# A change to a kernel

A Trainium2 kernel in Tile. Each change is traced through the code before it is run; then its result is given, and at the end why.

## The inputs

From the reference program:

~~~python
D_MODEL = 1024
BATCH = 1
SEQ = 512
DEPTH = 1
CHUNK = 64
Q_BLOCK = 128
FOX_HEADS = 8
FOX_HEAD_DIM = 64
FOX_WIDTH = FOX_HEADS * FOX_HEAD_DIM
MLSTM_HEADS = 4
MLSTM_INNER = D_MODEL
MLSTM_V_DIM = MLSTM_INNER // MLSTM_HEADS
MLSTM_QK_DIM = MLSTM_V_DIM // 2
CONV_WIDTH = 4
D_FF = -(-(8 * D_MODEL) // (3 * 256)) * 256
FOX_FORGET_BIAS = 3.0
MLSTM_FORGET_BIAS = 3.0
LN_EPS = 1e-5
IN_SPLITS = (FOX_WIDTH, FOX_WIDTH, FOX_WIDTH, FOX_HEADS,
             MLSTM_INNER, MLSTM_INNER, MLSTM_HEADS, MLSTM_HEADS, MLSTM_INNER,
             D_MODEL, D_MODEL)
D_IN = sum(IN_SPLITS)
kernel_name = "hybrid_fox_mlstm_adaln_deepnorm_block"
_first_inputs = setup_inputs
_narrow_inputs = setup_inputs
~~~

The reference program's inputs, by name, type and shape:

~~~text
x: float32 [1, 512, 1024]
c: float32 [1, 1024]
w_ada: float32 [1, 1024, 6144]
b_ada: float32 [1, 6144]
w_in: float32 [1, 1024, 6672]
b_in: float32 [1, 6672]
conv_w: float32 [1, 4, 1024]
conv_b: float32 [1, 1024]
w_mq: float32 [1, 4, 256, 128]
w_mk: float32 [1, 4, 256, 128]
mh_norm_g: float32 [1, 1024]
w_pa: float32 [1, 512, 1024]
w_pb: float32 [1, 1024, 1024]
w_out: float32 [1, 1024, 1024]
ln1_g: float32 [1, 1024]
ln1_b: float32 [1, 1024]
w_ffn_in: float32 [1, 1024, 5632]
w_ffn_down: float32 [1, 2816, 1024]
ln2_g: float32 [1, 1024]
ln2_b: float32 [1, 1024]
~~~

## The kernel

This version passes the check below. Parts that the changes do not touch are left out, as marked.

~~~python
import math
from contextlib import ExitStack
import concourse.bass as bass
import concourse.tile as tile
from concourse import bass_utils, mybir
from concourse._compat import with_exitstack
F32 = mybir.dt.float32
F32R = mybir.dt.float32r
BF16 = mybir.dt.bfloat16
AF = mybir.ActivationFunctionType
ALU = mybir.AluOpType
PSUM = bass.MemoryType.PSUM
DRAM = bass.MemoryType.DRAM
P = 128
D = 1024
S = 512
KT = 8
TB = 4
DFF = 2816
FT = DFF // P
NH = 8
MH = 4
QK_OFF = {"fq": 0, "fk": 512, "mu": 1544, "mo": 3600, "ga": 4624, "gb": 5648}
FM_BIAS = {"fq": 0, "fk": 4, "mu": 8, "mo": 16, "ga": 24, "gb": 32}
GV = 528
GVH = 264
EPS = 1e-5
ALPHA = 2.0 ** 0.25
NEG = -1.0e30
CW = 1056
CS = 1088
VW = TB * 258
START = [("mu", 0), ("mu", 1), ("fq", 0), ("fk", 0), ("fq", 1), ("fk", 1)]
def plan():
    out = [("start", k) for k in range(KT)]
    out += [("gv", j) for j in range(4)]
    def mu(h):
        return [("mu", 2 * h), ("mu", 2 * h + 1)]
    def mvqk(h):
        return [("mv", 2 * h), ("mv", 2 * h + 1), ("mqk", h)]
    out += mvqk(0)
    out += [("fq", 2), ("fk", 2)]
    out += mu(1) + mvqk(1)
    out += [("fq", 3), ("fk", 3)]
    out += mu(2)
    out += [("mo", 0), ("mo", 1)]
    out += mu(3)
    out += [("mo", 2), ("mo", 3)]
    out += mvqk(2)
    out += [("mo", 4), ("mo", 5)]
    out += mvqk(3)
    out += [("mo", 6), ("mo", 7)]
    for f in range(8):
        out += [("ga", f), ("gb", f), ("pa", f)]
        if f > 0:
            out += [("pb", f - 1)]
    out += [("pb", 7)]
    out += [("wo", k) for k in range(KT)]
    for f in range(FT):
        out += [("fg", f), ("fu", f)]
    for q in range(4):
        out += [("dn", q * 6 + j) for j in range(6)]
    return out
def chunk_width(key):
    n, i = key
    if n == "start":
        return len(START) * P
    if n == "gv":
        return 2 * GV
    if n == "mqk":
        return 512
    if n == "pa":
        return 512
    if n == "dn" and i % 6 == 5:
        return 512
    return 1024
PLAN = plan()
POOL_LO = [("start", 0), ("fg", 0), ("fu", 0), ("fg", 1), ("fu", 1)]
@with_exitstack
def block_kernel(ctx, tc, x, c, wada, wpk, cols, gvb, mvb, lnp, out):
    nc = tc.nc
    V, A, G, T = nc.vector, nc.scalar, nc.gpsimd, nc.tensor
    const = ctx.enter_context(tc.tile_pool(name="const", bufs=1))
    dram = ctx.enter_context(tc.tile_pool(name="dram", bufs=1, space=DRAM))
    ident = const.tile([P, P], F32, name="ident")
    G.memset(ident, 0.0)
    G.affine_select(out=ident, in_=ident, pattern=[[-1, P]], compare_op=ALU.not_equal, fill=1.0, base=0, channel_multiplier=1)
    ones = const.tile([P, P], F32, name="ones")
    G.memset(ones, 1.0)
    mhalf = const.tile([P, 1], F32, name="mhalf")
    G.memset(mhalf, -0.5)
    colt = const.tile([P, cols.shape[1]], F32, name="colt")
    const.tile([P, 32], F32, name="padC")
# ... lines 94 to 98 left out
    halfc = const.tile([P, 48], F32, name="halfc")
    mods = const.tile([P, 48], F32, name="mods")
    sc2p = const.tile([P, 8], F32, name="sc2p")
    stp = ctx.enter_context(tc.tile_pool(name="stp", bufs=4))
    offs = {}
    o = 0
    for key in PLAN:
        offs[key] = o
        o += P * chunk_width(key)
    st = {"n": 0, "tiles": {}, "resident": {}}
    AHEAD = 3
    def w_off(key):
        if key[0] in ("gv", "mv") or key in (("fg", 0), ("fu", 0), ("fg", 1), ("fu", 1)):
            return 0
        return 16
    def emit_chunk(i):
        key = PLAN[i]
        w = chunk_width(key)
        if key in (("wo", 6), ("wo", 7)):
            raw = adap.tile([P, VW], F32, tag="adaw", name=f"raw{i}", bufs=2)
        else:
            raw = stp.tile([P, CW], F32, tag="raw", name=f"raw{i}", bufs=3)
        st["dma"] = nc.sync.dma_start(raw[:, :w], wpk[offs[key]:offs[key] + P * w].rearrange("(p w) -> p w", p=P))
        if key in st["resident"]:
            hi, lo = st["resident"][key]
        else:
            hi, lo = (stp.tile([P, CS], F32R, tag=t_, name=f"{t_}{i}")[:, w_off(key):w_off(key) + w] for t_ in ("whi", "wlo"))
        st["hi"] = A.copy(hi[:, :w], raw[:, :w])
        (G if key in POOL_LO else V).tensor_tensor(lo[:, :w], raw[:, :w], hi[:, :w].bitcast(F32), ALU.subtract)
        st["tiles"][key] = (hi, lo)
    def prefetch(key, ahead):
        i = PLAN.index(key)
        while st["n"] < min(len(PLAN), i + 1 + ahead):
            emit_chunk(st["n"])
            st["n"] += 1
    def get(key, ahead=AHEAD):
        prefetch(key, ahead)
        return st["tiles"].pop(key)
    def mm3(ps, lhs, rhs, first, last, pin=False):
        lh, ll = lhs
        rh, rl = rhs
        m = T.matmul(ps, lh, rh, start=first, stop=False)
        if pin:
            tc.keep_in_program_order(m)
        T.matmul(ps, lh, rl, start=False, stop=False)
        T.matmul(ps, ll, rh, start=False, stop=last)
    def split(hi, lo, src):
        A.copy(hi, src)
        V.tensor_tensor(lo, src, hi.bitcast(F32), ALU.subtract)
    small = ctx.enter_context(tc.tile_pool(name="small", bufs=4))
    small.tile([P, 32], F32, name="padS", bufs=1)
    def ln_stats(src):
        stt = small.tile([P, 2, 6], F32, tag="lnst", name="lnst")
        for h in range(2):
            V.bn_stats(stt[:, h, :], src[:, h * 512:(h + 1) * 512])
        return stt
    def ln_finish(stt):
        mv = small.tile([P, 2], F32, tag="lnmv", name="lnmv")
        V.bn_aggr(mv, stt)
        rs = small.tile([P, 1], F32, tag="lnrs", name="lnrs")
        V.tensor_scalar(rs, mv[:, 1:2], EPS, None, ALU.add)
        G.tensor_tensor(rs, rs, mhalf, ALU.pow)
        return mv[:, 0:1], rs
    def nmr(mu_, rs):
        t = small.tile([P, 1], F32, tag="nmr", name="nmr")
        V.tensor_scalar(t, mu_, rs, -1.0, ALU.mult, ALU.mult)
        return t
    def after(ins, prev):
        tc.add_manual_dep(ins.ins, prev.ins.name, mybir.DependencyInfo(mybir.DependencyClass.NoSync, mybir.DependencyReason.DATA), reason="issue order")
        return ins
    def scope(**kw):
        e = ExitStack()
        return e, e.enter_context(tc.tile_pool(**kw))
    h_s, hp = scope(name="hp", bufs=1)
    hhi = hp.tile([P, KT, S], F32R, name="hhi")
    hlo = hp.tile([P, KT, S], F32R, name="hlo")
    mix_s, mix = scope(name="mix", bufs=1, side="right")
    atthi = mix.tile([P, 4, S], F32R, name="atthi")
    attlo = mix.tile([P, 4, S], F32R, name="attlo")
    mix.tile([P, 16], F32, name="padM")
    ps = ctx.enter_context(tc.tile_pool(name="ps", bufs=2, space=PSUM))
    def acc_tile(name):
        return ps.tile([P, S], F32, tag="acc", name=name)
    def s_tile(name):
        return ps.tile([P, S], F32, tag="s", name=name)
    def tr_tile(name):
        return ps.tile([P, S], F32, tag="tr", name=name)
    def o_tile(name):
        return ps.tile([P, S], F32, tag="o", name=name)
    rot = {"i": 0}
    def acc2(name):
        rot["i"] += 1
        return (acc_tile, s_tile, o_tile)[rot["i"] % 3](name)
    cb = mix.tile([P, D], F32, name="cb")
    bg = {"e": 0}
    ada_s, adap = scope(name="ada", bufs=2)
    def ada_load():
        e = bg["e"]
        bg["e"] += 1
        pool = xs if e < 16 and e % 4 >= 2 else adap
        wt = pool.tile([P, VW], F32, tag="adaw", name=f"adaw{e}", bufs=2)[:, 0:D]
        tc.keep_in_program_order(nc.sync.dma_start(wt, wada[e]))
        return e, wt
    def ada_reduce(e, wt, pin=False):
        t = small.tile([P, 1], F32, tag="adas", name=f"adas{e}")
        r_ = V.tensor_tensor_reduce(wt, wt, cb, 1.0, 0.0, ALU.mult, ALU.add, t)
        if pin:
            tc.keep_in_program_order(r_)
        V.tensor_tensor(mods[:, e:e + 1], t, b_ada[:, e:e + 1], ALU.add)
    def ada_pair(*loads):
        t = small.tile([P, 2], F32, tag="adap", name=f"adap{loads[0][0]}", bufs=2)
        for j, (_, wt) in enumerate(loads):
            V.tensor_tensor_reduce(wt, wt, cb, 1.0, 0.0, ALU.mult, ALU.add, t[:, j:j + 1])
        e = loads[0][0]
        V.tensor_tensor(mods[:, e:e + 2], t, b_ada[:, e:e + 2], ALU.add)
    def ada_block():
        if bg["e"] < 48:
            ada_reduce(*ada_load())
# ... lines 217 to 219 left out
    def evac_fm(name, b, ps):
# ... lines 221 to 223 left out
        if name == "fq":
            for hh in range(2):
                own, oth = halves[hh], halves[1 - hh]
                th = fox.tile([P, S], F32R, tag=f"qh{hh}", name=f"qh{hh}_{b}")
                tl = fox.tile([P, S], F32R, tag=f"ql{hh}", name=f"ql{hh}_{b}")
                A.activation(th[own, :], ps[own, :], AF.Identity, bias=bias[own])
                V.scalar_tensor_tensor(tl[own, :], ps[own, :], bias[own], th[own, :].bitcast(F32), ALU.add, ALU.subtract)
                nc.gpsimd.dma_start(th[oth, :], th[own, :])
                nc.gpsimd.dma_start(tl[oth, :], tl[own, :])
                qs[2 * b + hh] = (th, tl)
        elif name == "fk":
            for hh in range(2):
                own, oth = halves[hh], halves[1 - hh]
                t = fox.tile([P, S], F32R, tag=f"k{hh}", name=f"k{hh}_{b}")
                A.activation(t[own, :], ps[own, :], AF.Identity, bias=bias[own])
                V.scalar_tensor_tensor(t[oth, :], ps[own, :], bias[own], t[own, :].bitcast(F32), ALU.add, ALU.subtract)
                ks[2 * b + hh] = t
        elif name == "mu":
            t = mla.tile([P, S + 3], F32, tag="mup", name=f"mup{b}", bufs=3)
# ... lines 243 to 245 left out
        elif name == "mo":
            if b < 2:
                t = mla.tile([P, S], F32, tag="mo", name=f"mo{b}")
            else:
                t = mlb.tile([P, S], F32, tag="mo", name=f"mo{b}", bufs=4)
            A.activation(t, ps, AF.Tanh, bias=halfc[:, bc:bc + 1], scale=0.5)
            V.tensor_scalar(t, t, 1.0, halfc[:, 40 + b:41 + b], ALU.add, ALU.mult)
            return t
    xs_s, xs = scope(name="xs", bufs=4)
    crow = xs.tile([1, D], F32, name="crow", bufs=1)
    nc.sync.dma_start(crow, c.rearrange("(a d) -> a d", a=1))
    xts = []
    for tb in range(TB):
        xt = xs.tile([P, D], F32, tag="xt", name=f"xt{tb}")
        tc.keep_in_program_order(nc.sync.dma_start(xt, x[tb * P:(tb + 1) * P, :]))
        xts.append(xt)
    aw = [ada_load(), ada_load()]
    tc.keep_in_program_order(nc.sync.dma_start(colt, cols))
    for hf in range(2):
        s_ = slice(hf * S, hf * S + S)
        pc = tr_tile(f"pc{hf}")
        T.matmul(pc, ones[0:1, :], crow[:, s_], start=True, stop=True)
        A.activation(cb[:, s_], pc, AF.Silu)
    G.tensor_scalar(b_ada[:, 0:16:2], b_ada[:, 0:16:2], 1.0, None, ALU.add)
    for tb in range(TB):
        xt = xts[tb]
        mv = small.tile([P, 2], F32, tag="lnmv", name=f"xmv{tb}")
        V.bn_aggr(mv, ln_stats(xt))
        rs = small.tile([P, 1], F32, tag="lnrs", name=f"xrs{tb}")
        G.tensor_scalar(rs, mv[:, 1:2], EPS, None, ALU.add)
        pw = G.tensor_tensor(rs, rs, mhalf, ALU.pow)
        nm = small.tile([P, 1], F32, tag="nmr", name=f"xnm{tb}")
        G.tensor_scalar(nm, mv[:, 0:1], rs, -1.0, ALU.mult, ALU.mult)
        tc.keep_in_program_order(A.activation(xt, xt, AF.Identity, bias=nm, scale=rs))
    accs = [(acc_tile, s_tile, o_tile)[i // 2](f"st_{n}{b}") for i, (n, b) in enumerate(START)]
    def xtr(k):
        pt = tr_tile(f"xtr{k}")
        for tb in range(TB):
            T.transpose(pt[:, tb * P:(tb + 1) * P], xts[tb][:, k * P:(k + 1) * P], ident)
        return pt
    ada_pair(*aw)
    pts = [xtr(0)]
    for k in range(KT):
        if k > 0:
            ada_pair(ada_load(), ada_load())
        hi, lo = get(("start", k), ahead=0)
        if k + 1 < KT:
            pts.append(xtr(k + 1))
        pt = pts[k]
        sc, sh = mods[:, 2 * k:2 * k + 1], mods[:, 2 * k + 1:2 * k + 2]
        A.activation(hhi[:, k, :], pt, AF.Identity, bias=sh, scale=sc)
        ht = xs.tile([P, S], F32, tag="ht", name=f"ht{k}", bufs=2)
        A.activation(ht, pt, AF.Identity, bias=sh, scale=sc)
        V.tensor_tensor(hlo[:, k, :], ht, hhi[:, k, :].bitcast(F32), ALU.subtract)
        prefetch(("start", k), 1 if k < KT - 1 else 3)
        for i in range(len(START)):
            s_ = slice(i * P, (i + 1) * P)
            mm3(accs[i], (hi[:, s_], lo[:, s_]), (hhi[:, k, :], hlo[:, k, :]), k == 0, k == KT - 1)
    V.tensor_scalar(halfc[:, 0:40], b_in, 0.5, None, ALU.mult)
    V.tensor_scalar(halfc[:, 40:48], mh_g, 0.5, None, ALU.mult)
    xs_s.close()
    mla_s, mla = scope(name="mla", bufs=2)
    fox_s, fox = scope(name="fox", bufs=2, side="right")
    tri = fox.tile([P, P], F32, name="tri", bufs=1)
    G.memset(tri, 1.0)
    G.affine_select(out=tri, in_=tri, pattern=[[1, P]], compare_op=ALU.is_ge, fill=0.0, base=0, channel_multiplier=-1)
    identb = fox.tile([P, P], BF16, name="identb", bufs=1)
    G.tensor_copy(identb, ident)
    maskb = fox.tile([P, P], BF16, name="maskb", bufs=1)
    G.memset(maskb, 0.0)
    G.affine_select(out=maskb, in_=maskb, pattern=[[-1, P]], compare_op=ALU.is_ge, fill=NEG, base=0, channel_multiplier=1)
    for i, (n, b) in enumerate(START):
        evac_fm(n, b, accs[i])
    def hk(k, sl=slice(0, S)):
        return hhi[:, k, sl], hlo[:, k, sl]
    def gemm_fm(name, b):
        hi, lo = get((name, b))
        if name in ("ga", "gb") and b > 1:
            for _ in range(3):
                ada_block()
        ps = acc_tile(f"{name}{b}")
        for k in range(KT):
            s_ = slice(k * P, (k + 1) * P)
            mm3(ps, (hi[:, s_], lo[:, s_]), hk(k), k == 0, k == KT - 1)
            if k in (3, KT - 1):
                yield
        gemm_done[(name, b)] = ps
    gemm_done = {}
    queue = []
    def fill(n):
        while n > 0 and queue:
            try:
                next(queue[0])
                n -= 1
            except StopIteration:
                queue.pop(0)
    def drain():
        fill(10 ** 6)
    gvt = [fox.tile([P, GVH], F32, tag="pT", name=f"gvt{i}") for i in range(2)]
    for i in range(2):
        after(nc.sync.dma_start(gvt[i], gvb[i * GVH:(i + 1) * GVH].partition_broadcast(P)), st["dma"])
    mvt = {0: fox.tile([P, S], F32, tag="mvt", name="mvt0", bufs=1)}
    after(nc.sync.dma_start(mvt[0], mvb[0:S].partition_broadcast(P)), st["dma"])
    gpre = fox.tile([P, TB, 16], F32, name="gpre", bufs=1)
    v = fox.tile([P, TB, 512], F32, tag="v", name="v", bufs=1)
    gvw = [get(("gv", j), ahead=0) for j in range(4)]
    gv_bank = (acc_tile, acc_tile, s_tile, s_tile, acc_tile, acc_tile, o_tile, o_tile)
    def gv_half(hf, *tbs_):
        pg = {tb: gv_bank[hf * TB + tb](f"gv{hf}{tb}") for tb in tbs_}
# ... lines 355 to 360 left out
        for tb in tbs_:
# ... lines 362 to 366 left out
    for tb in range(TB):
        gv_half(0, tb)
    lf = fox.tile([P, TB, 12], F32, name="lf", bufs=1)
    g1_ = fox.tile([P, TB, 12], F32, name="gtmp", bufs=1)
    lfc = mix.tile([P, TB, 12], F32, name="lfc")
# ... lines 372 to 376 left out
    for tb in range(2, TB):
# ... lines 378 to 385 left out
    Fm = mix.tile([P, TB, 4], F32, name="Fm")
    V.tensor_copy(Fm, psFv[:, :, 0:4])
    gc = mix.tile([P, TB, 12], F32, name="gc")
# ... lines 389 to 391 left out
    for tb in range(TB):
        T.transpose(psR[0:12, tb * P:(tb + 1) * P], gc[:, tb, :], ident)
    gv_half(1, 2, 3)
    rows = fox.tile([12, S], F32, tag="L3", name="rows")
    V.tensor_copy(rows, psR[0:12, :])
    rowd = dram.tile([12, S], F32, name="rowd")
    nc.sync.dma_start(rowd[4:12, :], rows[4:12, :])
    Mr = fox.tile([4, S], F32, tag="L3", name="Mr")
    V.tensor_tensor_scan(Mr, rows[0:4, :], rows[0:4, :], 0.0, ALU.max, ALU.max)
    psM = s_tile("psM")
    for tb in range(TB):
        T.transpose(psM[:, tb * 4:(tb + 1) * 4], Mr[:, tb * P:(tb + 1) * P], ident[0:4, 0:4])
    em = mix.tile([P, TB, 4], F32, name="em")
    V.tensor_tensor(em, psM[:, 0:16].rearrange("p (t h) -> p t h", h=4), Fm, ALU.add)
    A.activation(em, em, AF.Exp, scale=-1.0)
    nM = fox.tile([4, S], F32, tag="pT", name="nM")
# ... lines 408 to 410 left out
    def conv(b):
        m = mup.pop(b)
        xc = mla.tile([P, S], F32, tag="xc", name=f"xc{b}")
# ... lines 414 to 416 left out
        th = mla.tile([P, S], F32, tag="th", name=f"th{b}", bufs=1)
# ... lines 418 to 421 left out
        hi = mla.tile([P, S], F32R, tag="uhi", name=f"uhi{b}")
        lo = mla.tile([P, S], F32R, tag="ulo", name=f"ulo{b}")
# ... lines 424 to 427 left out
    def gate_unit(name, f):
        yield from gemm_fm(name, f)
        bc = FM_BIAS[name] + f
        if f == 0:
            t = mla.tile([P, S], F32, tag="mo", name=f"t{name}{f}")
        else:
            t = hml.tile([P, S], F32, tag=name, name=f"t{name}{f}", bufs=2)
        A.activation(t, gemm_done.pop((name, f)), AF.Tanh, bias=halfc[:, bc:bc + 1], scale=0.5)
        (tas if name == "ga" else tbs)[f] = t
    def fm_unit(name, b):
        yield from gemm_fm(name, b)
        r = evac_fm(name, b, gemm_done.pop((name, b)))
        if name == "mo":
            mot[b] = r
    def prep_u(h):
        for i in range(2):
            b = 2 * h + i
            if b not in mup:
                yield from fm_unit("mu", b)
            conv(b)
    def prep(h):
        vl = mla.tile([P, TB, 258], F32R, tag="vx", name=f"vx{h}")
        vh = adap.tile([P, TB, 258], F32R, tag="adaw", name=f"vxh{h}", bufs=2)
# ... lines 451 to 453 left out
        for tb in range(TB):
# ... lines 455 to 459 left out
            vt = mla.tile([P, 256], F32, tag="th", name=f"vt{h}_{tb}", bufs=1)
# ... lines 461 to 464 left out
        hi, lo = get(("mqk", h))
        for i, dst in ((0, mq), (1, mk)):
# ... lines 467 to 471 left out
            t = mla.tile([P, S], F32, tag=f"qk{i}", name=f"qk{i}_{h}")
# ... lines 473 to 475 left out
    def fox_scores(h):
        fb = fox.tile([P, S], F32, tag="fb", name=f"fb{h}")
# ... lines 478 to 481 left out
        for qb in range(TB):
# ... lines 483 to 488 left out
            L = fox.tile([P, n], F32, tag=f"L{qb}", name=f"L{h}_{qb}")
            mx = small.tile([P, 1], F32, tag="mx", name=f"mx{h}_{qb}")
            V.tensor_tensor_reduce(L, ps[:, :n], fb[:, :n], -0.125, 3.0e38, ALU.add, ALU.min, mx)
            sm = small.tile([P, 1], F32, tag="sm", name=f"sm{h}_{qb}")
# ... lines 493 to 497 left out
    def fox_out(p, Ps, po):
        for kb in range(TB):
            n = S - kb * P
            pTs = {}
            for hh in (1, 0):
# ... lines 503 to 506 left out
                pT = fox.tile([P, S], F32, tag="pT", name=f"pT{h}_{kb}")
# ... lines 508 to 511 left out
            for hh in range(2):
                h = 2 * p + hh
                m = T.matmul(po[hh * 64:(hh + 1) * 64, kb * P:S], v[:, kb, h * 64:(h + 1) * 64], pTs[hh][:, :n], start=kb == 0, stop=kb == TB - 1)
                if hh:
                    tc.keep_in_program_order(m)
    mot = {}
    queue += [prep_u(0), prep(0), fm_unit("fq", 2), fm_unit("fk", 2), prep_u(1), prep(1)]
    queue += [fm_unit("fq", 3), fm_unit("fk", 3), prep_u(2), fm_unit("mo", 0), fm_unit("mo", 1), fm_unit("mu", 6), fm_unit("mu", 7)]
    fill(2)
    for p in range(NH // 2):
        Ps = []
        for h in (2 * p, 2 * p + 1):
            while h not in ks:
                fill(1)
            Ps.append(fox_scores(h))
            fill(1)
        fill(1)
        po = o_tile(f"fo{p}")
        fox_out(p, Ps, po)
        A.copy(atthi[:, p, :], po)
        V.tensor_tensor(attlo[:, p, :], po, atthi[:, p, :].bitcast(F32), ALU.subtract)
    drain()
    fox_s.close()
    hm_s, hmp = scope(name="hmp", bufs=1, side="right")
    hm = hmp.tile([P, KT, S], F32, name="hm")
    mlb_s, mlb = scope(name="mlb", bufs=2, side="right")
    mvt[1] = mlb.tile([P, S], F32, tag="mvt", name="mvt1", bufs=1)
    nc.sync.dma_start(mvt[1], mvb[S:D].partition_broadcast(P))
    SSC = 0.25 * 128 ** -0.5
    def ml_scores(h):
        nb = mlb.tile([P, S], F32, tag="nb", name=f"nb{h}")
        nc.scalar.dma_start(nb, rowd[h:h + 1, :].rearrange("a s -> (a s)").partition_broadcast(P))
        Ws = []
        for j in range(TB):
            n = S - j * P
            E = mlb.tile([P, n], F32, tag="E", name=f"E{h}_{j}")
            A.activation(E, nb[:, j * P:], AF.Exp, bias=gc[:, j, h:h + 1])
            G.affine_select(out=E[:, 0:P], in_=E[:, 0:P], pattern=[[1, P]], compare_op=ALU.is_ge, fill=0.0, base=0, channel_multiplier=-1)
            ps = s_tile(f"ms{h}_{j}")
            T.matmul(ps[:, :n], mk[h][:, j * P:(j + 1) * P], mq[h][:, j * P:], start=True, stop=True)
            V.scalar_tensor_tensor(E, ps[:, :n], SSC, E, ALU.mult, ALU.mult)
            Eh = mlb.tile([P, n], F32R, tag=f"Eh{j}", name=f"Eh{h}_{j}")
            El = mlb.tile([P, n], F32R, tag=f"El{j}", name=f"El{h}_{j}")
            split(Eh, El, E)
            Ws.append((Eh, El))
        return Ws
    def ml_num(h, tb, Ws):
# ... lines 559 to 562 left out
        stt = small.tile([P, 6], F32, tag="mst", name=f"mst{h}_{tb}")
        V.bn_stats(stt, po[:, 0:256])
        mv = small.tile([P, 2], F32, tag="mmv", name=f"mmv{h}_{tb}")
        V.bn_aggr(mv, stt)
        r = small.tile([P, 2], F32, tag="mr", name=f"mr{h}_{tb}")
        V.tensor_scalar(r[:, 0:1], po[:, 256:257], -1.0, em[:, tb, h:h + 1], ALU.mult, ALU.max)
        V.tensor_tensor(r[:, 0:1], po[:, 256:257], r[:, 0:1], ALU.max)
        V.reciprocal(r[:, 0:1], r[:, 0:1])
        V.tensor_scalar(r[:, 1:2], mv[:, 1:2], r[:, 0:1], r[:, 0:1], ALU.mult, ALU.mult)
        V.tensor_scalar(r[:, 1:2], r[:, 1:2], EPS, None, ALU.add)
        G.tensor_tensor(r[:, 1:2], r[:, 1:2], mhalf, ALU.pow)
        V.tensor_tensor(r[:, 1:2], r[:, 1:2], r[:, 0:1], ALU.mult)
        hn = mlb.tile([P, 256], F32, tag="hn", name=f"hn{h}_{tb}")
        V.tensor_scalar(hn, po[:, 0:256], mv[:, 0:1], r[:, 1:2], ALU.subtract, ALU.mult)
        return hn
    queue += [fm_unit("mo", 2), fm_unit("mo", 3), prep(2), fm_unit("mo", 4), fm_unit("mo", 5)]
    queue += [prep_u(3), prep(3), fm_unit("mo", 6), fm_unit("mo", 7)]
    queue += [gate_unit("ga", 0), gate_unit("gb", 0)]
    for h in range(MH):
        while h not in mk:
            fill(1)
        Ws = ml_scores(h)
# ... lines 585 to 587 left out
        for tb in range(TB):
            fill(1)
            nxt = ml_num(h, tb + 1, Ws) if tb + 1 < TB else None
            if nxt is None:
                fill(1)
            for i in range(2):
                T.transpose(tr[i][:, tb * P:(tb + 1) * P], hn[:, i * P:(i + 1) * P], ident)
            hn = nxt
        while 2 * h + 1 not in mot:
            fill(1)
        for i in range(2):
            b = 2 * h + i
            V.tensor_tensor(hm[:, b, :], tr[i], mot.pop(b), ALU.mult)
    drain()
    mlb_s.close()
    hml_s, hml = scope(name="hml", bufs=1, side="right")
    hmhi = [hml.tile([P, S], F32R, name=f"hmhi{b}") for b in range(KT)]
    hmlo = [hml.tile([P, S], F32R, name=f"hmlo{b}") for b in range(KT)]
    for b in range(KT):
        split(hmhi[b], hmlo[b], hm[:, b, :])
    def pb_block(f):
        pb = s_tile(f"pb{f}")
        hi, lo = get(("pb", f))
        for k in range(KT):
            s_ = slice(k * P, (k + 1) * P)
            mm3(pb, (hi[:, s_], lo[:, s_]), (hmhi[k], hmlo[k]), k == 0, k == KT - 1)
        tb_ = tbs.pop(f)
        V.scalar_tensor_tensor(tb_, tb_, 1.0, pb, ALU.add, ALU.mult)
        yt = tb_ if f > 0 else hml.tile([P, S], F32, tag="gb", name="y0", bufs=2)
        V.tensor_tensor(yt, tb_, tas.pop(f), ALU.add)
        return yt
    for f in range(KT):
# ... lines 620 to 622 left out
        pa = s_tile(f"pa{f}")
        hi, lo = get(("pa", f))
        for k in range(4):
            s_ = slice(k * P, (k + 1) * P)
            mm3(pa, (hi[:, s_], lo[:, s_]), (atthi[:, k, :], attlo[:, k, :]), k == 0, k == 3)
        V.scalar_tensor_tensor(tas[f], tas[f], 1.0, pa, ALU.add, ALU.mult)
        if f > 0:
            yt = pb_block(f - 1)
            if f == 1:
                mla_s.close()
                y_s, yp = scope(name="yp", bufs=1)
                yp.tile([P, 48], F32, name="padY")
                yhi = yp.tile([P, KT, S], F32R, name="yhi")
                ylo = yp.tile([P, KT, S], F32R, name="ylo")
            split(yhi[:, f - 1, :], ylo[:, f - 1, :], yt)
    split(yhi[:, KT - 1, :], ylo[:, KT - 1, :], pb_block(KT - 1))
    while bg["e"] < 48:
        ada_block()
    V.tensor_scalar(sc2p, mods[:, 24:32], 1.0, None, ALU.add)
    V.tensor_scalar(mods[:, 16:24], mods[:, 16:24], 0.5, None, ALU.mult)
    grow = dram.tile([2, 8, P], F32, name="grow")
    for i, c0 in ((0, 16), (1, 40)):
        pg = tr_tile(f"pg{i}")
        T.transpose(pg[0:8, 0:P], mods[:, c0:c0 + 8], ident)
        gt = small.tile([8, P], F32, tag="gt", name=f"gt{i}", bufs=1)
        V.tensor_copy(gt, pg[0:8, 0:P])
        nc.sync.dma_start(grow[i], gt)
    hml_s.close()
    hm_s.close()
    mix_s.close()
    x1_s, x1p = scope(name="x1p", bufs=1, side="right")
    xz = [x1p.tile([P, D], F32, name=f"xz{tb}") for tb in range(TB)]
    ln_s, lnq = scope(name="lnq", bufs=1, side="right")
    for k in range(4, KT):
        st["resident"][("wo", k)] = tuple(lnq.tile([P, D], F32R, tag=f"wr{n}{k}", name=f"wo{n}{k}") for n in ("h", "l"))
    lnq.tile([P, 16], F32, name="padL")
    g1b = lnq.tile([P, D], F32, name="g1b")
    l1g = lnq.tile([P, D], F32, name="l1g")
    l1b = lnq.tile([P, D], F32, name="l1b")
    ws = [get(("wo", k), ahead=0) for k in range(4)]
    nc.sync.dma_start(g1b, grow[0].rearrange("a b -> (a b)").partition_broadcast(P))
    nc.sync.dma_start(xz[0], x[0:P, :])
    ws += [get(("wo", k), ahead=0) for k in range(4, KT)]
    after(nc.sync.dma_start(l1g, lnp[0].partition_broadcast(P)), st["dma"])
    after(nc.sync.dma_start(l1b, lnp[1].partition_broadcast(P)), st["dma"])
    for tb in range(1, TB):
        after(nc.sync.dma_start(xz[tb], x[tb * P:(tb + 1) * P, :]), st["dma"])
    zst = [small.tile([P, 2, 6], F32, tag="zst", name=f"zst{tb}") for tb in range(TB)]
    def resid1(tb, half, ps):
        s_ = slice(half * S, half * S + S)
        t = lnq.tile([P, S], F32, tag="zt", name=f"zt{half}{tb}", bufs=2)
        V.tensor_tensor(t, ps, g1b[:, s_], ALU.mult)
        V.scalar_tensor_tensor(xz[tb][:, s_], xz[tb][:, s_], ALPHA, t, ALU.mult, ALU.add)
        V.bn_stats(zst[tb][:, half, :], xz[tb][:, s_])
    def wo_mm(ps, half, k, tb, first, last, pin):
        hi, lo = ws[k]
        s_ = slice(half * S, half * S + S)
        ts_ = slice(tb * P, (tb + 1) * P)
        mm3(ps, (yhi[:, k, ts_], ylo[:, k, ts_]), (hi[:, s_], lo[:, s_]), first, last, pin)
    wops, seen = {}, {}
    def wo_seg(half, tb, ks_):
        if (half, tb) not in wops:
            wops[(half, tb)] = acc2(f"wo{half}{tb}")
        for k in ks_:
            n = seen.get((half, tb), 0)
            wo_mm(wops[(half, tb)], half, k, tb, n == 0, n == KT - 1, k == ks_[0])
            seen[(half, tb)] = n + 1
    xhs = {}
    def ln1_a(tb):
        mu_, rs = ln_finish(zst[tb])
        V.scalar_tensor_tensor(xz[tb], xz[tb], mu_, l1g, ALU.subtract, ALU.mult)
        V.scalar_tensor_tensor(xz[tb], xz[tb], rs, l1b, ALU.mult, ALU.add)
        mu_, rs = ln_finish(ln_stats(xz[tb]))
        xh = lnq.tile([P, D], F32, tag="xh", name=f"xh{tb}")
        A.activation(xh, xz[tb], AF.Identity, bias=nmr(mu_, rs), scale=rs)
        xhs[tb] = xh
    def ln1_b(tb):
        xh = xhs.pop(tb)
        ts_ = slice(tb * P, (tb + 1) * P)
        h32 = lnq.tile([P, KT, P], F32, tag="h32", name=f"h32{tb}", bufs=3)
        h32s[tb] = h32
        for g in range(2):
            pt = tr_tile(f"h2t{tb}{g}")
            for i in range(4):
                T.transpose(pt[:, i * P:(i + 1) * P], xh[:, (g * 4 + i) * P:(g * 4 + i + 1) * P], ident)
            for i in range(4):
                d = g * 4 + i
                s_ = slice(i * P, (i + 1) * P)
                sh, sc = mods[:, 32 + d:33 + d], sc2p[:, d:d + 1]
                A.activation(h32[:, d, :] if tb < TB - 1 else hhi[:, d, ts_], pt[:, s_], AF.Identity, bias=sh, scale=sc)
                if tb == TB - 1:
                    V.tensor_scalar(h32[:, d, :], pt[:, s_], sc, sh, ALU.mult, ALU.add)
            if tb == TB - 1:
                ds_ = slice(g * 4, g * 4 + 4)
                V.tensor_tensor(hlo[:, ds_, ts_], h32[:, ds_, :], hhi[:, ds_, ts_].bitcast(F32), ALU.subtract)
        if tb < TB - 1:
            split(hhi[:, :, ts_], hlo[:, :, ts_], h32)
    h32s = {}
    def build_t(a, b):
        ts_ = slice(a * P, (a + 1) * P)
        b11, b21 = h32s[a][:, 0:4, :], h32s[a][:, 4:8, :]
        b12, b22 = h32s[b][:, 0:4, :], h32s[b][:, 4:8, :]
        tt = [stp.tile([P, CW], F32, tag="raw", name=f"tt{i}_{a}", bufs=3) for i in range(2)]
        t = [tt[i // 2][:, (i % 2) * S:(i % 2) * S + S].rearrange("p (k t) -> p k t", k=4) for i in range(4)]
        V.tensor_tensor(t[0], b11, b12, ALU.subtract)
        V.scalar_tensor_tensor(t[1], b22, -1.0, t[0], ALU.mult, ALU.subtract)
        V.tensor_tensor(t[2], b22, b12, ALU.subtract)
        V.scalar_tensor_tensor(t[3], b21, -1.0, t[1], ALU.mult, ALU.subtract)
        for i in range(4):
            A.copy(thi[:, i, :, ts_], t[i])
            V.tensor_tensor(tlo[:, i, :, ts_], t[i], thi[:, i, :, ts_].bitcast(F32), ALU.subtract)
    lo4, hi4, all8 = range(4), range(4, KT), range(KT)
    wo_seg(0, 0, lo4)
    wo_seg(1, 0, lo4)
    wo_seg(0, 1, lo4)
    wo_seg(0, 0, hi4)
    resid1(0, 0, wops[(0, 0)])
    wo_seg(1, 0, hi4)
    resid1(0, 1, wops[(1, 0)])
    ln1_a(0)
    wo_seg(0, 1, hi4)
    resid1(1, 0, wops[(0, 1)])
    wo_seg(1, 1, all8)
    resid1(1, 1, wops[(1, 1)])
    ln1_a(1)
    wo_seg(0, 2, all8)
    resid1(2, 0, wops[(0, 2)])
    ln1_b(0)
    wo_seg(1, 2, all8)
    resid1(2, 1, wops[(1, 2)])
    ln1_a(2)
    wo_seg(0, 3, lo4)
    ln1_b(1)
    wo_seg(1, 3, lo4)
    NF0 = 3
    first = []
    for k, key in enumerate((("fg", 2), ("fu", 2))):
        st["resident"][key] = tuple(lnq.tile([P, D], F32R, tag=f"wr{n}{4 + k}", name=f"f{n}{k}") for n in ("h", "l"))
    for f in range(NF0):
        with tc.high_priority():
            w_ = get(("fg", f), ahead=0), get(("fu", f), ahead=0)
        first.append((*w_, acc2(f"fg{f}"), acc2(f"fu{f}")))
    wo_seg(0, 3, hi4)
    resid1(3, 0, wops[(0, 3)])
    wo_seg(1, 3, hi4)
    resid1(3, 1, wops[(1, 3)])
    ln1_a(3)
    def ffn_mm(ps, w, sl, pin=False, ks_=range(KT)):
        hi, lo = w
        for k in ks_:
            s_ = slice(k * P, (k + 1) * P)
            mm3(ps[:, sl], (hi[:, s_], lo[:, s_]), hk(k, sl), k == 0, k == KT - 1, pin and k == ks_[0])
    y_s.close()
    ada_s.close()
    tp_s, tp = scope(name="tp", bufs=1)
    thi = tp.tile([P, 4, 4, 256], F32R, name="thi")
    tlo = tp.tile([P, 4, 4, 256], F32R, name="tlo")
    raws = {}
    def chunk(n, f, half):
        o_ = offs[(n, f)]
        return wpk[o_:o_ + P * D].rearrange("(p w) -> p w", p=P)[:, half * S:half * S + S]
    def load_pair(f):
        if f >= FT:
            return
        g = stp.tile([P, CW], F32, tag="raw", name=f"rawg{f}", bufs=3)[:, 0:D]
        nc.sync.dma_start(g, wpk[offs[("fg", f)]:offs[("fg", f)] + P * D].rearrange("(p w) -> p w", p=P))
        w = tp.tile([P, 3 * S], F32, tag="raw", name=f"raws{f}", bufs=2)
        s1, s3, u2 = (w[:, i * S:(i + 1) * S] for i in range(3))
        for d in (s1, s3):
            nc.sync.dma_start(d, chunk("fu", f, 0))
        nc.sync.dma_start(u2, chunk("fu", f, 1))
        nc.gpsimd.dma_start(s1, chunk("fu", f, 1), accum_op=ALU.add)
        nc.gpsimd.dma_start(s3, chunk("fg", f, 0), accum_op=ALU.add)
        raws[f] = (g, w)
    for f, (wg, wu, pg, pu) in enumerate(first):
        ffn_mm(pg, wg, slice(0, 256), True, lo4)
        if f == 2:
            ln1_b(3)
        ffn_mm(pg, wg, slice(0, 256), True, hi4)
        ffn_mm(pu, wu, slice(0, 256), True)
        if f == 0:
            ln1_b(2)
    build_t(0, 2)
    build_t(1, 3)
    load_pair(NF0)
    load_pair(NF0 + 1)
    for wg, wu, pg, pu in first:
        ffn_mm(pg, wg, slice(256, 512))
        ffn_mm(pu, wu, slice(256, 512))
    ln_s.close()
    NHI = NF0
    a_s, ap_ = scope(name="ap", bufs=1, side="right")
    ahi, alo = ([ap_.tile([P, S], F32R, name=f"a{n}{f}") for f in range(NHI)] for n in ("h", "l"))
    ap_.tile([P, 32], F32, name="padA")
    af = {f: ap_.tile([P, S], F32, name=f"af{f}") for f in range(NHI, FT)}
    ft_s, ftp = scope(name="ftp", bufs=2)
    for f, (_, _, pg, pu) in enumerate(first):
        t = ftp.tile([P, 7, 256], F32, tag="r", name=f"at{f}", bufs=1).rearrange("p a t -> p (a t)")[:, 0:S]
        A.activation(t, pg, AF.Silu)
        V.tensor_tensor(t, t, pu, ALU.mult)
        split(ahi[f], alo[f], t)
    HB = 256
    def unit_src(f, u):
        g, w = raws[f]
        if u == "g":
            return g
        if u == "s13":
            return w[:, 0:D]
        if u == "u2":
            return w[:, D:]
        t = ftp.tile([P, D], F32, tag="s24", name=f"s24_{f}", bufs=1)
        V.tensor_tensor(t[:, 0:S], w[:, 0:S], g[:, 0:S], ALU.add)
        V.tensor_tensor(t[:, S:], t[:, 0:S], g[:, S:], ALU.add)
        return t
    order = []
    for f in range(NF0, FT):
        three = [(f, "g"), (f, "s13"), (f, "s24")]
        order += ([] if (f - NF0) % 2 else three) + [(f, "u2")] + (three if (f - NF0) % 2 else [])
    made, un = {}, {"n": 0, "tile": 0, "t": None}
    def make_units(tile):
        while un["n"] < len(order):
            f, u = order[un["n"]]
            second = u == "u2" and (f - NF0) % 2 == 1
            if not second and un["tile"] > tile + 3:
                return
            un["n"] += 1
            if not second:
                un["t"] = [stp.tile([P, CS], F32R, tag=t_, name=f"{t_}u{un['n']}") for t_ in ("whi", "wlo")]
                un["tile"] += 1
            s_ = slice(S, D) if second else slice(0, S if u == "u2" else D)
            hi, lo = (t_[:, s_] for t_ in un["t"])
            split(hi, lo, unit_src(f, u))
            made[(f, u)] = (hi, lo, un["tile"] - 1)
    def prod(f, u, half, b, ps):
        if (f, u) not in made:
            make_units(un["tile"] - 3)
        hi, lo, tile = made[(f, u)]
        make_units(tile)
        for k in range(4):
            s_ = slice(half * S + k * P, half * S + (k + 1) * P)
            if b[0] == "t":
                r = [t_[:, int(b[1]) - 1, k, :] for t_ in (thi, tlo)]
            else:
                kk, ts_ = (int(b[1]) - 1) * 4 + k, slice((int(b[2]) - 1) * HB, int(b[2]) * HB)
                r = hk(kk, ts_)
            mm3(ps, (hi[:, s_], lo[:, s_]), r, k == 0, k == 3, k == 0)
    for f in range(NF0, FT):
        b1, b26, b57, b34 = s_tile(f"p1_{f}"), acc_tile(f"p26_{f}"), o_tile(f"p57_{f}"), tr_tile(f"p34_{f}")
        h1, h2 = slice(0, HB), slice(HB, S)
        r = ftp.tile([P, 7, HB], F32, tag="r", name=f"r{f}", bufs=1)
        p1 = ftp.tile([P, 1, HB], F32, tag="p1", name=f"p1s{f}")
        prods = {"g": [(0, "b11", b1[:, h1]), (1, "b21", b26[:, h1])],
                 "s13": [(0, "t1", b57[:, h1]), (1, "t3", b57[:, h2])],
                 "s24": [(0, "t2", b26[:, h2]), (1, "b22", b34[:, h1])],
                 "u2": [(0, "t4", b34[:, h2])]}
        def two(ps):
            return ps.rearrange("p (a t) -> p a t", a=2)
        for u in ("g", "s13", "s24", "u2") if (f - NF0) % 2 == 0 else ("u2", "g", "s13", "s24"):
            for half, b, ps_ in prods[u]:
                prod(f, u, half, b, ps_)
                if b == "b11":
                    A.copy(p1[:, 0, :], ps_)
        V.tensor_tensor(r[:, 0:3:2, :], two(b26), p1.to_broadcast([P, 2, HB]), ALU.add)
# ... lines 886 to 890 left out
        load_pair(f + 2)
    st["n"] = PLAN.index(("dn", 0))
    prefetch(("dn", 0), AHEAD)
    ft_s.close()
    tp_s.close()
    h_s.close()
    f_s, fin = scope(name="fin", bufs=1)
    fin.tile([P, 48], F32, name="padF")
    g2b = fin.tile([P, D], F32, name="g2b")
    l2g = fin.tile([P, D], F32, name="l2g")
    l2b = fin.tile([P, D], F32, name="l2b")
# ... lines 902 to 904 left out
    for n, l in (("h", ahi), ("l", alo)):
        l += [fin.tile([P, S], F32R, name=f"a{n}{f}") for f in range(NHI, FT)]
    dst_ = [fin.tile([P, 4, 6], F32, name=f"dst{tb}") for tb in range(TB)]
    def dn_mm(ps, k, tb, w):
        hi, lo = w
        s_ = slice((k % 4) * 256, (k % 4) * 256 + 256)
        ts_ = slice(tb * P, (tb + 1) * P)
        mm3(ps[:, 0:256], (ahi[k][:, ts_], alo[k][:, ts_]), (hi[:, s_], lo[:, s_]), k == 0, k == FT - 1)
    def resid2(tb, q, ps):
        s_ = slice(q * 256, q * 256 + 256)
        t = fin.tile([P, 256], F32, tag="zt", name=f"dzt{q}{tb}", bufs=2)
        V.tensor_tensor(t, ps[:, 0:256], g2b[:, s_], ALU.mult)
        V.scalar_tensor_tensor(xz[tb][:, s_], xz[tb][:, s_], ALPHA, t, ALU.mult, ALU.add)
        V.bn_stats(dst_[tb][:, q, :], xz[tb][:, s_])
    for q in range(4):
        pss = [acc2(f"dn{q}{tb}") for tb in range(TB)]
        kl = FT if q < 3 else 8
        for k in range(kl):
            if k % 4 == 0:
                w = get(("dn", q * 6 + k // 4))
            if q == 0:
                for f in (range(NHI, 8) if k == 0 else range(k + 7, min(k + 8, FT))):
                    split(ahi[f], alo[f], af[f])
            for tb in range(TB):
                dn_mm(pss[tb], k, tb, w)
        if q == 3:
            ws = [get(("dn", q * 6 + j), ahead=0) for j in range(2, 6)]
        for tb in range(TB):
            for k in range(kl, FT):
# ... lines 934 to 938 left out
            for hf in range(2):
                s_ = slice(hf * S, hf * S + S)
                V.scalar_tensor_tensor(xz[tb][:, s_], xz[tb][:, s_], mu_, l2g[:, s_], ALU.subtract, ALU.mult)
                V.scalar_tensor_tensor(xz[tb][:, s_], xz[tb][:, s_], rs, l2b[:, s_], ALU.mult, ALU.add)
                nc.sync.dma_start(out[tb * P:(tb + 1) * P, s_], xz[tb][:, s_])
    f_s.close()
    a_s.close()
    x1_s.close()
def _layout(inp):
    import numpy as np
    f = {k: np.asarray(a)[0] for k, a in inp.items()}
    w_in = f["w_in"]
    def fm(w, c0):
        kt = w.shape[0] // P
        return w[:, c0:c0 + P].reshape(kt, P, P).transpose(1, 0, 2).reshape(P, kt * P)
    def rows(w, k0, k1, c0, c1):
        return w[k0 * P:k1 * P, c0:c1].reshape(k1 - k0, P, c1 - c0).transpose(1, 0, 2).reshape(P, -1)
    gcols = list(range(3596, 3600)) + list(range(1536, 1544)) + list(range(3592, 3596)) + list(range(1024, 1536))
    wgv = w_in[:, gcols]
    def chunk(key):
        n, i = key
        if n == "start":
            return np.concatenate([w_in[i * P:(i + 1) * P, QK_OFF[m] + b * P:QK_OFF[m] + (b + 1) * P] for m, b in START], axis=1)
        if n == "gv":
            return rows(wgv, 2 * i, 2 * i + 2, 0, GV)
        if n in QK_OFF:
            return fm(w_in, QK_OFF[n] + i * P)
        if n == "mv":
            c0 = 2568 + (i // 2) * 256
            return rows(w_in, (i % 2) * 4, (i % 2) * 4 + 4, c0, c0 + 256)
        if n == "mqk":
            return np.concatenate([fm(f["w_mq"][i], 0), fm(f["w_mk"][i], 0)], axis=1)
        if n == "pa":
            return fm(f["w_pa"], i * P)
        if n == "pb":
            return fm(f["w_pb"], i * P)
        if n == "wo":
            return rows(f["w_out"], i, i + 1, 0, D)
        if n == "fg":
            return fm(f["w_ffn_in"], i * P)
        if n == "fu":
            return fm(f["w_ffn_in"], DFF + i * P)
        q, j = divmod(i, 6)
        return rows(f["w_ffn_down"], 4 * j, min(4 * j + 4, FT), q * 256, q * 256 + 256)
    parts = []
    for key in PLAN:
        a = chunk(key)
        assert a.shape == (P, chunk_width(key)), (key, a.shape)
        parts.append(np.ascontiguousarray(a).reshape(-1))
    wpk = np.concatenate(parts)
    order = [b for k in range(8) for b in (8 + k, k)] + list(range(16, 24)) + list(range(32, 40)) + list(range(24, 32)) + list(range(40, 48))
    wada = np.ascontiguousarray(f["w_ada"].T.reshape(48, P, D)[order])
    b_in = f["b_in"]
    def colsof(a):
        return a.reshape(-1, P).T
# ... lines 994 to 997 left out
    return {
        "x": f["x"], "c": f["c"], "wada": wada, "wpk": wpk, "cols": np.ascontiguousarray(cols),
        "gvb": np.ascontiguousarray(b_in[gcols]), "mvb": np.ascontiguousarray(b_in[2568:3592]),
        "lnp": np.stack([f["ln1_g"], f["ln1_b"], f["ln2_g"], f["ln2_b"]]),
    }
_INS = ["x", "c", "wada", "wpk", "cols", "gvb", "mvb", "lnp"]
def kernel(**inputs):
# ... lines 1005 to 1009 left out
    for name in _INS:
        a = np.ascontiguousarray(laid[name])
        arrays[f"in_{name}_dram"] = a
        args.append(nc.dram_tensor(f"in_{name}_dram", a.shape, mybir.dt.from_np(a.dtype), kind="ExternalInput").ap())
    args.append(nc.dram_tensor("out_0_dram", (S, D), F32, kind="ExternalOutput").ap())
# ... lines 1015 to 1019 left out
~~~

## The check

Each version is built for the chip and then run in the instruction-level simulator with its race detector on. The run must end, and the outputs must be finite and agree with the reference within bounds. A version can fail by a data race, a semaphore race, a deadlock, NaN or inf, wrong values, a read of memory that it has not written, or a refusal by the build. The simulator fills memory that was never written with NaN and refuses most reads of bytes that still belong to an earlier tile. Tile gives a tile its slot at its first write; tiles of one tag take their slots in the order in which the code first writes them, while other ready work may be reordered; a deadlock over slots is found when the kernel is built. The race detector takes semaphore waits and drains, with what follows from them, as order. Queue order serves between TensorE's matmuls and transposes, except in the row-tile case below; on another engine it does not order a compute instruction's write after an earlier compute instruction's read, whatever the distance. It also counts as data races, when nothing orders them, two engines on one PSUM bank and 32-partition quadrant, reads included; two matmuls from different row tiles of one tiling mode into one bank and quadrant; and two Pool instructions in which different Q7 cores both read or both write the same 16 partitions, the cores being counted from each operand's start partition. A wait on an engine's compute instruction covers its earlier compute instructions. Most reads of SBUF or PSUM bytes last written under another tensor's name are refused, padding included.

## Change 1, to the kernel above

~~~diff
--- before.py
+++ after.py
@@ -75,7 +75,8 @@
         return 512
     return 1024
 PLAN = plan()
-POOL_LO = [("start", 0), ("fg", 0), ("fu", 0), ("fg", 1), ("fu", 1)]
+POOL_LO = [("start", 0)]
+LATE_LO = [(n, f) for f in range(3) for n in ("fg", "fu")]
 @with_exitstack
 def block_kernel(ctx, tc, x, c, wada, wpk, cols, gvb, mvb, lnp, out):
     nc = tc.nc
@@ -114,7 +115,7 @@
     def emit_chunk(i):
         key = PLAN[i]
         w = chunk_width(key)
-        if key in (("wo", 6), ("wo", 7)):
+        if key in (("wo", 6), ("wo", 7), ("fu", 1), ("fg", 2)):
             raw = adap.tile([P, VW], F32, tag="adaw", name=f"raw{i}", bufs=2)
         else:
             raw = stp.tile([P, CW], F32, tag="raw", name=f"raw{i}", bufs=3)
@@ -124,8 +125,16 @@
         else:
             hi, lo = (stp.tile([P, CS], F32R, tag=t_, name=f"{t_}{i}")[:, w_off(key):w_off(key) + w] for t_ in ("whi", "wlo"))
         st["hi"] = A.copy(hi[:, :w], raw[:, :w])
-        (G if key in POOL_LO else V).tensor_tensor(lo[:, :w], raw[:, :w], hi[:, :w].bitcast(F32), ALU.subtract)
+        if key in LATE_LO:
+            late.append((lo[:, :w], raw[:, :w], hi[:, :w]))
+        else:
+            (G if key in POOL_LO else V).tensor_tensor(lo[:, :w], raw[:, :w], hi[:, :w].bitcast(F32), ALU.subtract)
         st["tiles"][key] = (hi, lo)
+    late = []
+    def late_lo(n):
+        for _ in range(n):
+            lo, raw, hi = late.pop(0)
+            V.tensor_tensor(lo, raw, hi.bitcast(F32), ALU.subtract)
     def prefetch(key, ahead):
         i = PLAN.index(key)
         while st["n"] < min(len(PLAN), i + 1 + ahead):
@@ -714,7 +723,7 @@
                     V.tensor_scalar(h32[:, d, :], pt[:, s_], sc, sh, ALU.mult, ALU.add)
             if tb == TB - 1:
                 ds_ = slice(g * 4, g * 4 + 4)
-                V.tensor_tensor(hlo[:, ds_, ts_], h32[:, ds_, :], hhi[:, ds_, ts_].bitcast(F32), ALU.subtract)
+                st["hlo3"] = V.tensor_tensor(hlo[:, ds_, ts_], h32[:, ds_, :], hhi[:, ds_, ts_].bitcast(F32), ALU.subtract)
         if tb < TB - 1:
             split(hhi[:, :, ts_], hlo[:, :, ts_], h32)
     h32s = {}
@@ -724,7 +733,8 @@
         b12, b22 = h32s[b][:, 0:4, :], h32s[b][:, 4:8, :]
         tt = [stp.tile([P, CW], F32, tag="raw", name=f"tt{i}_{a}", bufs=3) for i in range(2)]
         t = [tt[i // 2][:, (i % 2) * S:(i % 2) * S + S].rearrange("p (k t) -> p k t", k=4) for i in range(4)]
-        V.tensor_tensor(t[0], b11, b12, ALU.subtract)
+        t0 = V.tensor_tensor(t[0], b11, b12, ALU.subtract)
+        after(t0, st["hlo3"])
         V.scalar_tensor_tensor(t[1], b22, -1.0, t[0], ALU.mult, ALU.subtract)
         V.tensor_tensor(t[2], b22, b12, ALU.subtract)
         V.scalar_tensor_tensor(t[3], b21, -1.0, t[1], ALU.mult, ALU.subtract)
@@ -755,18 +765,18 @@
     ln1_b(1)
     wo_seg(1, 3, lo4)
     NF0 = 3
-    first = []
     for k, key in enumerate((("fg", 2), ("fu", 2))):
         st["resident"][key] = tuple(lnq.tile([P, D], F32R, tag=f"wr{n}{4 + k}", name=f"f{n}{k}") for n in ("h", "l"))
-    for f in range(NF0):
-        with tc.high_priority():
-            w_ = get(("fg", f), ahead=0), get(("fu", f), ahead=0)
-        first.append((*w_, acc2(f"fg{f}"), acc2(f"fu{f}")))
+    with tc.high_priority():
+        fw = [get(key, ahead=0) for key in LATE_LO[:5]]
     wo_seg(0, 3, hi4)
     resid1(3, 0, wops[(0, 3)])
     wo_seg(1, 3, hi4)
     resid1(3, 1, wops[(1, 3)])
     ln1_a(3)
+    late_lo(1)
+    fw.append(get(("fu", 2), ahead=0))
+    first = [(fw[2 * f], fw[2 * f + 1], acc2(f"fg{f}"), acc2(f"fu{f}")) for f in range(NF0)]
     def ffn_mm(ps, w, sl, pin=False, ks_=range(KT)):
         hi, lo = w
         for k in ks_:
@@ -794,14 +804,26 @@
         nc.gpsimd.dma_start(s1, chunk("fu", f, 1), accum_op=ALU.add)
         nc.gpsimd.dma_start(s3, chunk("fg", f, 0), accum_op=ALU.add)
         raws[f] = (g, w)
-    for f, (wg, wu, pg, pu) in enumerate(first):
-        ffn_mm(pg, wg, slice(0, 256), True, lo4)
-        if f == 2:
-            ln1_b(3)
-        ffn_mm(pg, wg, slice(0, 256), True, hi4)
-        ffn_mm(pu, wu, slice(0, 256), True)
-        if f == 0:
-            ln1_b(2)
+    def ffn_pass(f, i):
+        for w, p_ in ((first[f][0], first[f][2]), (first[f][1], first[f][3])):
+            for k in range(KT):
+                m = T.matmul(p_[:, 0:256], w[i // 2][:, k * P:(k + 1) * P], hk(k, slice(0, 256))[i % 2], start=i == 0 and k == 0, stop=i == 2 and k == KT - 1)
+                if k == 0:
+                    tc.keep_in_program_order(m)
+    ffn_pass(0, 0)
+    ffn_pass(1, 0)
+    late_lo(1)
+    ffn_pass(0, 1)
+    ln1_b(2)
+    ffn_pass(1, 1)
+    late_lo(2)
+    ffn_pass(0, 2)
+    ffn_pass(2, 0)
+    ffn_pass(1, 2)
+    ln1_b(3)
+    late_lo(2)
+    ffn_pass(2, 1)
+    ffn_pass(2, 2)
     build_t(0, 2)
     build_t(1, 3)
     load_pair(NF0)
~~~

### Trace

1. The hunks in diff order.
 - `POOL_LO` shrinks to `("start", 0)`. `LATE_LO` lists fg0, fu0, fg1, fu1, fg2, fu2.
 - `emit_chunk`: the raws of fu1 and fg2 go to `adap`, tag "adaw" (2 slots). The `lo` subtraction of the `LATE_LO` keys goes into the list `late`, and `late_lo(n)` issues it on VectorE.
 - `ln1_b`: for tb 3, the handle of the `hlo` subtraction is kept in `st["hlo3"]`.
 - `build_t`: its first subtraction `t0` gets `after(t0, st["hlo3"])`. It touches tags "raw" and "h32".
 - The loads of `first` are regrouped: five chunks before `wo_seg(0, 3, hi4)`, then fu2 after `ln1_a(3)`. The `acc2` calls move later.
 - `ffn_pass` replaces `ffn_mm` for columns 0:256, interleaving six accumulation groups, `ln1_b(2)`, `ln1_b(3)` and the late subtractions.

2. Does each deferred `lo` exist before it is read? The `late_lo` counts are 1, 1, 2, 2, which makes 6 for six entries.
 - fg0 comes after `ln1_a(3)`, and fu0 before `ffn_pass(0, 1)`.
 - fg1 and fu1 come before `ffn_pass(0, 2)`, and fg2 and fu2 before `ffn_pass(2, 1)`.
 - In `ffn_pass` the `lo` reads happen only at i = 2 (`w[i // 2]` gives 0, 0, 1). `ffn_pass(0, 2)`, `(1, 2)` and `(2, 2)` each follow their writers. This closes.

3. Does `ffn_pass` compute the same three products? `hk(...)[i % 2]` gives hhi, hlo, hhi, and the weights are hi, hi, lo, so the products are hi·hi, hi·lo and lo·hi, as in `mm3`. Eight k steps run per pass, with start at i = 0, k = 0 and stop at i = 2, k = 7. Columns 0:256 of `hhi`/`hlo` come from `ln1_b(0)` and `ln1_b(1)`, both earlier. The values agree.

4. Do interleaved groups clear each other's bits? The Trainium skill's PSUM page says a `first_mm` clears the whole 2 KiB bank over the quadrants written, so two open groups in one bank would spoil each other. The six tiles come from six consecutive `acc2` calls over tags acc, s and o with 2 slots each. Each [P, 512] F32 tile fills one bank, so there are six distinct banks. The later start on columns 256:512 comes after each first half has finished. Between first halves nothing restarts a bank. This closes.

5. Are the accumulator slots obtainable? Counting the wo tiles 0..7, (0,3) is index 6 and (1,3) is index 7. The `first` tiles are 8..13, and tags repeat every 3. fg2 (12) needs the slot of index 6, and fu2 (13) that of index 7. Both are released by `resid1(3, 0)` and `resid1(3, 1)`, which do not read any `first` tile. The moved calls keep the same rotation, since no other `acc2` call lies between. This closes.

6. Do the raw slots run out? fg0, fu0 and fg1 hold the three "raw" slots of `stp`, and fu1 and fg2 hold the two "adaw" slots once wo6 and wo7 have been split. fu2 is the fourth "raw", and `late_lo(1)` for fg0 stands before `fw.append(get(("fu", 2), ahead=0))`. That subtraction needs a "wlo" slot. The four are held by wo0..wo3, whose last reader is `wo_seg(1, 3, lo4)`, earlier. fg2 and fu2 in wrh4/wrl4 and wrh5/wrl5 wait for wo4 and wo5, read by the `hi4` segments, which do not depend on them. No cycle here. An adaw tile is [P, 1032] F32 and the chunk is 1024 wide, so it fits.

7. Are the operands legal? VectorE reads SBUF F32 and writes F32R in SBUF, the same form as the other chunks. All operands start at partition 0, so no inputs in different quadrants arise. This closes.

8. Can `t0` really wait for `hlo3`? The slots of tag "h32" decide this:
 `h32 = lnq.tile([P, KT, P], F32, tag="h32", name=f"h32{tb}", bufs=3)`.
 There are four tiles, h320..h323, on three slots. First writes follow code order: h320 in `ln1_b(0)`, h321 in `ln1_b(1)`, h322 in `ln1_b(2)`. h323 is first written in `ln1_b(3)` by `V.tensor_scalar(h32[:, d, :], pt[:, s_], sc, sh, ALU.mult, ALU.add)`, and needs one of the three released.

9. Who are the last readers of each?
 - h320: `split(hhi..., hlo..., h32)`, then `build_t(0, 2)` as b11 and b21.
 - h322: its split, then `build_t(0, 2)` as b12 and b22.
 - h321: its split, then `build_t(1, 3)`, which also reads h323.
 A release depends on all accessors, so h323 can only take the slot of h320 or h322 after reads in `build_t(0, 2)`. h321 cannot be first, because `build_t(1, 3)` reads h323 itself.

10. Before the change, was this satisfiable although `build_t(0, 2)` comes later in the code? Yes. `t0` read only h320 and h322 and wrote a "raw" slot, so it could be scheduled while the `ln1_b(3)` writes waited. Reordering of ready work made the three slots enough. The TensorE pins do not bear on this: the transposes of `ln1_b(3)` are unpinned, and `build_t` issues no matmul.

11. What does the new edge add? `after(ins, prev)` puts `ins` behind `prev`, so `t0` may not be placed before `st["hlo3"]`. That handle is set for g = 0 and then g = 1, and the last value is the subtraction with `h32[:, 4:8, :]` of h323 as input. It is stored only for tb = 3, and `ln1_b(3)` precedes both `build_t` calls, so the key exists.

12. The loop follows:
 - `hlo3` reads h323, so it needs the first write of h323.
 - That write needs a slot from h320 or h322.
 - h320 is released after `t0` (b11) and t[3] (b21). h322 is released after `t0` (b12), t[1] and t[2] (b22).
 - `t0` needs `hlo3`.
 Could h320 be released without `t0`? No: b11 is `h32s[a][:, 0:4, :]` with a = 0, and `t0` reads it. Could h322? No, `t0` reads b12. Could the NoSync class relax the edge? It removes a semaphore, not the placement order, and slot allocation happens in that same placement. The cycle stays closed whatever the priorities.

13. The remaining places: `load_pair` and the second half passes are unchanged, and the "raw" tiles of `build_t` follow six late subtractions that free them. Nothing fails earlier there. The left-out regions do not hold the definitions of `ln1_b`, `build_t` or `after`, all printed in full.

14. Weighing: the deferred subtractions, the reordered passes and the banks hold. The fault is the order edge of `build_t(0, 2)` behind a reader of h323, while h323 can get its slot only from tiles which that same `build_t(0, 2)` frees. It holds on every schedule, and slot cycles are found when the kernel is built. The forecast is a deadlock reported at build time.

Verdict before the run: it deadlocks (chance of passing: 4 in 100).

### Result

The version deadlocked.

~~~text
DeadlockException: Deadlock detected!
Tile raws5_5599 (needed by I-5600, InstDMACopy from kernel.py::802) is waiting for a slot of tag 'raw' of pool 'tp' (bufs=2); all of that tag's slots are held by raws3_5258, raws4_5266.
Tile h323_5165 (needed by I-5172, InstTensorScalarPtr from kernel.py::723) is waiting for a slot of tag 'h32' of pool 'lnq' (bufs=3); all of that tag's slots are held by h320_4818, h321_4900, h322_5078.
If the tiles on a line above must be live at the same time, raise bufs= for their tag or give some of them another tag.
  line 1037, in kernel: with tile.TileContext(nc, schedule_with_timeline_sim=True) as tc:
~~~

## Trying a fix

Step 12 found this loop: `h323` waits at line 723 while `h320` to `h322` hold its tag; the `raws5` line follows from it. A repair needs a fourth slot: `g1b`, equally large and last read in `resid1(3, 1)`, gives one and keeps the edge.

~~~diff
--- before.py
+++ after.py
@@ -666,5 +666,5 @@
         st["resident"][("wo", k)] = tuple(lnq.tile([P, D], F32R, tag=f"wr{n}{k}", name=f"wo{n}{k}") for n in ("h", "l"))
     lnq.tile([P, 16], F32, name="padL")
-    g1b = lnq.tile([P, D], F32, name="g1b")
+    g1b = lnq.tile([P, D], F32, tag="g1b", name="g1b", bufs=1)
     l1g = lnq.tile([P, D], F32, name="l1g")
     l1b = lnq.tile([P, D], F32, name="l1b")
@@ -709,5 +709,6 @@
         xh = xhs.pop(tb)
         ts_ = slice(tb * P, (tb + 1) * P)
-        h32 = lnq.tile([P, KT, P], F32, tag="h32", name=f"h32{tb}", bufs=3)
+        last = tb == TB - 1
+        h32 = lnq.tile([P, KT, P], F32, tag="g1b" if last else "h32", name=f"h32{tb}", bufs=1 if last else 3)
         h32s[tb] = h32
         for g in range(2):
~~~

`h323` now waits only for the reads of `g1b`, all ahead of `ln1_a(3)`, so `hlo3` no longer needs `build_t(0, 2)`. Both tiles take 4096 bytes per partition, so no space is added, and every part of `h323` is written before it is read. The remaining risk is a hidden fault: the raws of fu1 and fg2 are read after `ada_s.close()`, on bytes that `thi` takes. Tile should make those writes wait for the last use. Chance of passing: 80 in 100.

The patched version passed the check.

The pass confirms the slot cycle and shows that reads of fu1 and fg2 after `ada_s.close()` bring no fault here; it tells nothing of a chip, where the patched version was not run. The patch cures the fault and keeps `after(t0, st["hlo3"])`. The try's "A repair needs a fourth slot" holds only while that edge stays: the kernel before the change passes with three slots and without the edge. It gives up no overlap: `h323` already depended on `resid1(3, 1)` through `ln1_a(3)`. The edge of `build_t(1, 3)` needs no mending, since it reads `h323` anyway.

## Why change 1 failed

The rule comes from the check's terms and the code: a tile gets its slot at its first write, and a slot is freed only after all uses of its tile, so no edge may put one of those uses behind work which needs that slot; `t0` is such a use of both `h320` and `h322`. In the passing kernel the same four tiles shared three slots, but without the edge `t0` could be placed while `h323` waited.

On a chip. The build stops while the instructions are being ordered, so no program exists and nothing reaches a chip.

The trace in hindsight. Steps 8 to 12 decided it, and step 12's reading of the NoSync edge as a placement order is borne out by the runs.

Step 13 is false in "six late subtractions that free them": `build_t` takes the `stp` tag "raw", and only four of the six chunks (fg0, fu0, fg1, fu2) use it, while fu1 and fg2 use "adaw".

No step rested on left-out lines.

To carry over. When a manual order edge is added, check whether the instruction it holds back is a reader that must release a slot, and whether the edge's source depends on a tile waiting for a slot of that same tag.
